# Putting the SP (sync DMA) queue under the manual schedule, with later slots for DMA stores and one more RG-LRU pipeline stage

A Trainium2 kernel in Tile, reviewed for correctness before it was run.

## The reference

~~~python
import math
import jax, jax.numpy as jnp
from jax import lax
import numpy as np
D_MODEL = 1024
BATCH = 1
SEQ = 2048
DEPTH = 1
EXPAND = 2
D_MIX = EXPAND * D_MODEL
D_CONV = D_MIX // 2
D_LRU = D_MIX - D_CONV
N_CONV_HEADS = 8
N_LRU_HEADS = 16
LRU_HEAD_DIM = D_LRU // N_LRU_HEADS
SHORT_CONV_WIDTH = 3
LRU_CONV_WIDTH = 4
RG_LRU_C = 8.0
RMS_EPS = 1e-6
IN_COLS = 4 * D_CONV + 2 * D_LRU
kernel_name = "hymba_shortconv_rglru_hybrid"
def rms_norm(x, g):
    xf = x.astype(jnp.float32)
    xf = xf * lax.rsqrt(jnp.mean(xf * xf, axis=-1, keepdims=True) + RMS_EPS)
    return xf.astype(x.dtype) * g
def headwise_rms_norm(y, n_heads, g):
    b, s, d = y.shape
    yh = y.reshape(b, s, n_heads, d // n_heads).astype(jnp.float32)
    yh = yh * lax.rsqrt(jnp.mean(yh * yh, axis=-1, keepdims=True) + RMS_EPS)
    return yh.reshape(b, s, d).astype(y.dtype) * g
def causal_depthwise_conv(u, w):
    k_width = w.shape[0]
    s = u.shape[1]
    up = jnp.pad(u, ((0, 0), (k_width - 1, 0), (0, 0)))
    out = up[:, 0:s, :] * w[0]
    for k in range(1, k_width):
        out = out + up[:, k:k + s, :] * w[k]
    return out
def short_conv_mixer(b_gate, c_gate, x_in, conv_w):
    return b_gate * causal_depthwise_conv(c_gate * x_in, conv_w)
def _lru_combine(left, right):
    a1, b1 = left
    a2, b2 = right
    return a1 * a2, a2 * b1 + b2
def rg_lru_mixer(x_in, conv_w, conv_b, w_a, b_a, w_i, b_i, lam):
    bsz, s, d = x_in.shape
    u = causal_depthwise_conv(x_in, conv_w) + conv_b
    uh = u.reshape(bsz, s, N_LRU_HEADS, LRU_HEAD_DIM)
    r = jax.nn.sigmoid(jnp.einsum('bshd,hde->bshe', uh, w_a).reshape(bsz, s, d) + b_a)
    i = jax.nn.sigmoid(jnp.einsum('bshd,hde->bshe', uh, w_i).reshape(bsz, s, d) + b_i)
    log_a = RG_LRU_C * r.astype(jnp.float32) * jax.nn.log_sigmoid(lam.astype(jnp.float32))
    a = jnp.exp(log_a)
    mult = jnp.sqrt(-jnp.expm1(2.0 * log_a))
    drive = mult * (i * u).astype(jnp.float32)
    _, h = lax.associative_scan(_lru_combine, (a, drive), axis=1)
    return h.astype(x_in.dtype)
def setup_inputs(seed: int = 0) -> dict:
    key = jax.random.key(seed)
    ks = jax.random.split(key, 16)
    f32 = jnp.float32
    x = jax.random.normal(ks[0], (BATCH, SEQ, D_MODEL), f32)
    ln_g = 1.0 + 0.02 * jax.random.normal(ks[1], (D_MODEL,), f32)
    w_in = jax.random.normal(ks[2], (D_MODEL, IN_COLS), f32) * D_MODEL ** -0.5
    conv_w = jax.random.normal(ks[3], (SHORT_CONV_WIDTH, D_CONV), f32) * SHORT_CONV_WIDTH ** -0.5
    lru_conv_w = jax.random.normal(ks[4], (LRU_CONV_WIDTH, D_LRU), f32) * LRU_CONV_WIDTH ** -0.5
    lru_conv_b = 0.02 * jax.random.normal(ks[5], (D_LRU,), f32)
    w_a = jax.random.normal(ks[6], (N_LRU_HEADS, LRU_HEAD_DIM, LRU_HEAD_DIM), f32) * LRU_HEAD_DIM ** -0.5
    b_a = 0.02 * jax.random.normal(ks[7], (D_LRU,), f32)
    w_i = jax.random.normal(ks[8], (N_LRU_HEADS, LRU_HEAD_DIM, LRU_HEAD_DIM), f32) * LRU_HEAD_DIM ** -0.5
    b_i = 0.02 * jax.random.normal(ks[9], (D_LRU,), f32)
    a_init = jax.random.uniform(ks[10], (D_LRU,), f32, minval=0.9, maxval=0.999)
    lam = jnp.log(a_init) - jnp.log1p(-a_init)
    conv_out_g = 1.0 + 0.02 * jax.random.normal(ks[11], (D_CONV,), f32)
    lru_out_g = 1.0 + 0.02 * jax.random.normal(ks[12], (D_LRU,), f32)
    w_out = jax.random.normal(ks[13], (D_MIX, D_MODEL), f32) * D_MIX ** -0.5
    final_g = 1.0 + 0.02 * jax.random.normal(ks[14], (D_MODEL,), f32)
    return {"x": x, "ln_g": ln_g, "w_in": w_in, "conv_w": conv_w,
            "lru_conv_w": lru_conv_w, "lru_conv_b": lru_conv_b,
            "w_a": w_a, "b_a": b_a, "w_i": w_i, "b_i": b_i, "lam": lam,
            "conv_out_g": conv_out_g, "lru_out_g": lru_out_g,
            "w_out": w_out, "final_g": final_g}
def reference(x, ln_g, w_in, conv_w, lru_conv_w, lru_conv_b, w_a, b_a, w_i, b_i,
              lam, conv_out_g, lru_out_g, w_out, final_g):
    h = x
    for _ in range(DEPTH):
        xn = rms_norm(h, ln_g)
        proj = jnp.einsum('bsd,de->bse', xn, w_in)
        splits = [D_CONV, 2 * D_CONV, 3 * D_CONV, 4 * D_CONV, 4 * D_CONV + D_LRU]
        b_gate, c_gate, x_conv, g_conv, x_lru, g_lru = jnp.split(proj, splits, axis=-1)
        y_conv = short_conv_mixer(b_gate, c_gate, x_conv, conv_w)
        y_conv = headwise_rms_norm(y_conv, N_CONV_HEADS, conv_out_g) * jax.nn.silu(g_conv)
        y_lru = rg_lru_mixer(x_lru, lru_conv_w, lru_conv_b, w_a, b_a, w_i, b_i, lam)
        y_lru = headwise_rms_norm(y_lru, N_LRU_HEADS, lru_out_g) * jax.nn.silu(g_lru)
        y = jnp.concatenate([y_conv, y_lru], axis=-1)
        h = h + jnp.einsum('bse,ed->bsd', y, w_out)
    return rms_norm(h, final_g)
_drawn_inputs = setup_inputs
def setup_inputs(seed=0):
    import zlib
    import numpy as np
    out = dict(_drawn_inputs(seed))
    spreads = {}
    factors = {'ln_g': 2.87,
     'b_a': 8.0,
     'b_i': 8.0,
     'conv_out_g': 32.34,
     'lru_out_g': 32.691,
     'final_g': 8.26,
     'lru_conv_b': 3.058}
    for name, (base, spread) in spreads.items():
        noise = np.random.default_rng([zlib.crc32(name.encode()), seed]).standard_normal(out[name].shape)
        drawn = base * np.exp(spread * noise) if base else spread * noise
        out[name] = __import__('jax').numpy.asarray(drawn.astype(out[name].dtype))
    for name, factor in factors.items():
        out[name] = (out[name] * factor).astype(out[name].dtype)
    return out
~~~

## The kernel before

This version passed the check below.

Parts that the change does not touch are left out, as marked.

~~~python
from contextlib import ExitStack
import numpy as np
import concourse.bass as bass
import concourse.bacc as bacc
import concourse.tile as tile
from concourse import mybir
from concourse.bass_utils import run_bass_kernel_spmd
from concourse.masks import make_identity
from concourse._compat import with_exitstack
F32 = mybir.dt.float32
F32R = mybir.dt.float32r
AF = mybir.ActivationFunctionType
ALU = mybir.AluOpType
P = 128
D = 1024
S = 2048
C = 512
NC = S // C
NB = C // P
KT = D // P
EPS = 1e-6
PE = mybir.EngineType.PE
R = 64
LN_G, CW, LW, LB, BA, BI, CG, LG = 0, 8, 32, 64, 72, 80, 88, 96
NPAR = 104
GB, GC, GX, GG, GLX, GLG = 0, 8, 16, 24, 32, 40
@with_exitstack
def hymba_kernel(ctx: ExitStack, tc: tile.TileContext, x, xt, w_in, par, lamc, w_gate, w_out, final_g, out):
    nc = tc.nc
    tp_ = ctx.enter_context(tc.tile_pool(name="tset", bufs=1))
    sp = ctx.enter_context(tc.tile_pool(name="sset", bufs=7))
    rawp = ctx.enter_context(tc.tile_pool(name="rawp", bufs=8))
    work = ctx.enter_context(tc.tile_pool(name="work", bufs=1))
    const = ctx.enter_context(tc.tile_pool(name="const", bufs=1))
    small = ctx.enter_context(tc.tile_pool(name="small", bufs=1))
    psu = ctx.enter_context(tc.tile_pool(name="psu", bufs=5, space=bass.MemoryType.PSUM))
    pss = ctx.enter_context(tc.tile_pool(name="pss", bufs=2, space=bass.MemoryType.PSUM))
    psn = ctx.enter_context(tc.tile_pool(name="psn", bufs=1, space=bass.MemoryType.PSUM))
    dram = ctx.enter_context(tc.tile_pool(name="dram", bufs=1, space=bass.MemoryType.DRAM))
    yd = [dram.tile([NB, P, 2 * KT, P], F32, name=f"yd{c}") for c in range(NC)]
    rsd = [dram.tile([NB, 3 * KT, P], F32, name=f"rsd{c}") for c in range(NC)]
    rsx = [dram.tile([NB, P], F32, name=f"rsx{c}") for c in range(2)]
    xnd = [dram.tile([KT, P, C], F32, name=f"xnd{c}") for c in range(2)]
    sd = [dram.tile([7, P, 2, C], F32, name=f"sd{n}") for n in range(3 * KT)]
    so = {(ph, m): dram.tile([7, P, 2, C], F32, name=f"so{ph}{m}") for ph in range(2) for m in range(NB)}
    td = {(t, j): dram.tile([4, P, C], F32, name=f"td{t}{j}") for t in (2, 3) for j in range(NB)}
    od = [dram.tile([P, D], F32, name=f"od{b}") for b in range(S // P)]
    def wt(tag, name, n=2 * C, dt=F32, bufs=1):
        return work.tile([P, n], dt, tag=tag, bufs=bufs, name=name)
    IG, O2, HL = 2, 2, 4
    def piece(name):
        return rawp.tile([P, C], F32, tag="raw", name=name)
    def aux(name):
        return small.tile([P, C], F32, tag="aux", bufs=4, name=name)
# ... lines 55 to 57 left out
    for b in range(NB):
        nc.sync.dma_start(x0[b], x[b * P:(b + 1) * P, :])
    pt = const.tile([P, NPAR], F32, name="pt")
    nc.scalar.dma_start(pt, par)
    ident = const.tile([P, P], F32, name="ident")
    make_identity(nc, ident)
    eps = const.tile([P, 1], F32, name="eps")
    nc.vector.memset(eps, EPS)
    warm = const.tile([P, 1], F32, name="warm")
    nc.scalar.activation(out=warm, in_=eps, func=AF.Exp)
    lam = const.tile([P, KT], F32, name="lam")
    nc.scalar.dma_start(lam, lamc)
    sel = const.tile([P, 3 * R], F32R, name="sel")
# ... lines 71 to 74 left out
    inv_hd = const.tile([R, 1], F32, name="inv_hd")
# ... lines 76 to 78 left out
    hx = const.tile([P, KT, 4], F32, name="hx")
    hp = const.tile([P, KT, 2], F32, name="hp")
    hl = const.tile([P, KT], F32, name="hl")
    klam = const.tile([P, KT], F32, name="klam")
    nklam = const.tile([P, KT], F32, name="nklam")
    def make_klam():
        w = [small.tile([P, KT], F32, tag=f"kl{j}", name="kl") for j in range(4)]
        neg, s, s2, acc = w
        nc.vector.tensor_scalar(out=neg, in0=lam, scalar1=-1.0, scalar2=None, op0=ALU.mult)
        nc.vector.tensor_tensor(out=s, in0=lam, in1=neg, op=ALU.min)
# ... lines 89 to 92 left out
        nc.vector.tensor_tensor(out=s, in0=s, in1=acc, op=ALU.mult)
        nc.vector.tensor_tensor(out=s2, in0=s, in1=s, op=ALU.mult)
        nc.vector.tensor_scalar(out=acc, in0=s2, scalar1=1.0 / 15, scalar2=1.0 / 13,
                                op0=ALU.mult, op1=ALU.add)
        for k in (11, 9, 7, 5, 3):
            nc.vector.tensor_tensor(out=acc, in0=acc, in1=s2, op=ALU.mult)
            nc.vector.tensor_scalar(out=acc, in0=acc, scalar1=1.0 / k, scalar2=None, op0=ALU.add)
        nc.vector.tensor_tensor(out=acc, in0=acc, in1=s2, op=ALU.mult)
        nc.vector.tensor_tensor(out=acc, in0=acc, in1=s, op=ALU.mult)
        nc.vector.tensor_tensor(out=acc, in0=acc, in1=s, op=ALU.add)
# ... lines 103 to 115 left out
    def tick():
# ... lines 117 to 123 left out
        if work_on[0] is not None and next(work_on[0], 0) == 0:
            work_on[0] = None
    def tt(out, a, b, op, eng=None):
        (eng or nc.vector).tensor_tensor(out=out, in0=a, in1=b, op=op)
    def low(v, hl, eng=None):
        tt(hl[1], v, hl[0].bitcast(F32), ALU.subtract, eng)
    def s_tile(dst, i):
        t = sp.tile([P, 2, C], F32R, tag="s", name="s")
        dst[i] = (t[:, 0, :], t[:, 1, :])
        return t
    def s_plan(n, r, dst):
        a11, a12, a21, a22 = r
        t, tiles = {}, {}
        def add(i):
            if i == 2:
                t[2] = aux("s1")
                tt(t[2], a21, a22, ALU.add)
            elif i == 1:
                t[1] = aux("s2")
                tt(t[1], t[2], a11, ALU.subtract)
            elif i == 3:
                tt(a21, a11, a21, ALU.subtract)
            else:
                tt(t[1], a12, t[1], ALU.subtract)
        def val(i):
            return {0: a11, 1: t.get(1), 2: t.get(2), 3: a21, 4: a12, 5: t.get(1), 6: a22}[i]
        def hi(i):
            tiles[i] = s_tile(dst, i)
            nc.scalar.copy(dst[i][0], val(i))
        def lo(i, eng=None):
            low(val(i), dst[i], eng)
            if PLAIN <= n < 3 * KT:
                at(2 if eng else 1, lambda: nc.sync.dma_start(sd[n][i], tiles[i].bitcast(F32)))
        g = nc.gpsimd if n < 3 * KT else None
        return [lambda: (add(2), add(1)),
                lambda: (hi(0), lo(0, g), add(3)),
                lambda: hi(1),
                lambda: (hi(3), lo(1)),
                lambda: (hi(2), lo(3), add(5)),
                lambda: (hi(4), lo(4, g), lo(2)),
                lambda: hi(5),
                lambda: (hi(6), lo(6, g), lo(5))]
    def s_loads(src, dst):
        def one(i):
            tile_ = s_tile(dst, i)
            nc.sync.dma_start(tile_.bitcast(F32), src[i])
        return [lambda: None] + [lambda i=i: one(i) for i in ORDER]
    PLAIN = 3
    ORDER = (0, 1, 3, 2, 4, 5, 6)
    def t_tile(dst, i, j):
        hi = tp_.tile([P, C], F32R, tag=f"th{i}{j}", name="th")
        lo = tp_.tile([P, C], F32R, tag=f"tl{i}{j}", name="tl")
        return hi, lo
    class TPrep:
        def __init__(self, j, r, dst):
            self.j, self.r, self.dst, self.t = j, r, dst, {}
        def add(self, i):
            b11, b12, b21, b22 = (self.r.get(n) for n in range(4))
            t = self.t
            if i == 2:
                t[2] = aux("t1")
                tt(t[2], b12, b11, ALU.subtract)
            elif i == 1:
                t[1] = aux("t2")
                tt(t[1], b22, t[2], ALU.subtract)
            elif i == 3:
                tt(b12, b22, b12, ALU.subtract)
            else:
                tt(t[1], b21, t[1], ALU.subtract)
        def whole(self):
            b11, b12, b21, b22 = (self.r[n] for n in range(4))
            self.t = {1: b22, 2: b11, 6: b21}
            for i in (0, 5, 4):
                self.hi(i)
            self.lo(0)
            tt(b11, b12, b11, ALU.subtract)
            self.lo(5)
            tt(b12, b22, b12, ALU.subtract)
            self.hi(2)
            self.hi(3)
            tt(b22, b22, b11, ALU.subtract)
            self.hi(1)
            self.lo(4)
            self.lo(1)
            tt(b21, b21, b22, ALU.subtract)
            self.hi(6, b21)
            self.lo(3)
            self.lo(2)
            self.lo(6, None, b21)
        def val(self, i):
            b11, b12, b21, b22 = (self.r.get(n) for n in range(4))
            return {0: b11, 1: self.t.get(1), 2: self.t.get(2), 3: b12, 4: b21, 5: b22,
                    6: self.t.get(1)}[i]
        def hi(self, i, v=None):
            self.dst[i, self.j] = hl = t_tile(self.dst, i, self.j)
            nc.scalar.copy(hl[0], self.val(i) if v is None else v)
        def lo(self, i, eng=None, v=None):
            low(self.val(i) if v is None else v, self.dst[i, self.j], eng)
    steps = [(kind, 0, k) for k in range(KT) for kind in "lab"]
    steps += [(kind, 1, k) for k in (1, 0, *range(2, KT)) for kind in "lab"]
# ... lines 224 to 230 left out
    def load_z(h, m, zr, wait):
        r = [piece("raw") for _ in range(4)]
        fs = []
        for i in range(2):
# ... lines 235 to 238 left out
            for q in range(2):
                zz = r[2 * i + q].rearrange("p (k t) -> p k t", k=NB)
                zq = z2[:, q * C:(q + 1) * C] if zr else piece("zr")
                k0 = (1 - h) * KT + q * NB
                nc.sync.dma_start(zz, yd[c][b, :, k0:k0 + NB, :])
                zq = zq.rearrange("p (k t) -> p k t", k=NB)
                if h == 1:
                    nc.sync.dma_start(zq, rsd[c][b:b + 1, k0:k0 + NB, :].broadcast_to((P, NB, P)))
                else:
                    nc.sync.dma_start(zq[:64], rsd[c][b:b + 1, k0:k0 + NB, :].broadcast_to((64, NB, P)))
                    k0 += KT
                    nc.sync.dma_start(zq[64:], rsd[c][b:b + 1, k0:k0 + NB, :].broadcast_to((64, NB, P)))
                fs.append(lambda zz=zz, zq=zq: tt(zz, zz, zq, ALU.mult))
        if wait is not None:
# ... lines 253 to 255 left out
    def load_s(n, d=2):
# ... lines 257 to 261 left out
        for i in range(2):
            for q in range(2):
                nc.sync.dma_start(r[2 * i + q], w_in[cols[kind][i] + k, q])
        return r
    hlc = [0]
    def hl_tile(name, n=1):
        hlc[0] += n
        return [wt("hl", name, dt=F32R, bufs=HL) for _ in range(n)]
    def hl_done(n):
        hlc[0] -= n
    place = [0]
# ... lines 273 to 282 left out
    def jobs():
        tjobs = [(t, j) for t in (2, 3) for j in range(NB)]
        for ph, m in ((0, 0), (0, 1), (1, 0), (1, 1), (0, 2), (0, 3)):
            (a11, a12, a21, a22), fs = load_z(ph, m, False, None)
            yield
            yield
            for f in fs[:2]:
                f()
            yield
            for f in fs[2:]:
                f()
            yield
            x_ = aux("s3")
            tt(x_, a11, a21, ALU.subtract)
            tt(a21, a21, a22, ALU.add)
            b = {}
            def blocks():
                if tjobs:
                    b[0] = tjobs.pop(0)
                    b[1] = [piece("traw") for _ in range(4)]
                    for p, src in zip(b[1], w_blocks(*b[0])):
                        nc.sync.dma_start(p, src)
            def sums():
                if b:
                    b11, b12, b21, b22 = b[1]
                    tt(b11, b12, b11, ALU.subtract)
                    tt(b12, b22, b12, ALU.subtract)
            def more():
                if b:
                    b11, b12, b21, b22 = b[1]
                    tt(b22, b22, b11, ALU.subtract)
                    tt(b21, b21, b22, ALU.subtract)
                    for n, v in enumerate((b22, b11, b12, b21)):
                        nc.sync.dma_start(td[b[0]][n], v)
                    b.clear()
            blocks()
            prev = None
            nothing = lambda: None
            items = [(0, a11, lambda: tt(a11, a21, a11, ALU.subtract)), (3, x_, nothing), (2, a21, nothing),
                     (1, a11, nothing), (4, a12, lambda: tt(a12, a12, a11, ALU.subtract)),
                     (6, a22, nothing), (5, a12, nothing)]
            for n, (i, v, after) in enumerate(items):
                if prev:
                    prev()
                    prev = None
                if n in (2, 5):
                    sums()
                if n in (3, 6):
                    more()
                if n == 3:
                    blocks()
                while not may():
                    yield
                t, = hl_tile("so")
                nc.scalar.copy(t[:, 0:C], v)
                def prev(t=t, i=i, v=v, after=after, dst=so[ph, m]):
                    tt(t[:, C:2 * C], v, t[:, 0:C].bitcast(F32), ALU.subtract)
                    after()
                    at(1, lambda: nc.sync.dma_start(
                        dst[i], t.bitcast(F32).rearrange("p (h c) -> p h c", h=2)))
                    at(2, lambda: hl_done(1))
                yield
            prev()
            made.add((ph, m))
    class TParts:
        def __init__(self, t, dst):
            self.t, self.dst, self.r = t, dst, {}
            self.order = [(i, j) for i in ORDER for j in range(2)]
            self.order += [(i, j) for j in (2, 3) for i in ORDER]
            self.loaded = self.split = 0
        def load(self, n):
            for i, j in self.order[self.loaded:n]:
                w = w_blocks(self.t, j)
                src = {0: w[0], 4: w[2], 5: w[3]}.get(i)
                if src is None:
                    src = td[self.t, j][(1, 2, 3, 6).index(i)]
                self.r[i, j] = piece("traw")
                nc.sync.dma_start(self.r[i, j], src)
            self.loaded = max(n, self.loaded)
        def parts(self, n):
            todo = self.order[self.split:n]
            for q in range(0, len(todo), 2):
                for i, j in todo[q:q + 2]:
                    self.dst[i, j] = t_tile(self.dst, i, j)
                    nc.scalar.copy(self.dst[i, j][0], self.r[i, j])
                for i, j in todo[q:q + 2]:
                    low(self.r[i, j], self.dst[i, j])
                self.split += len(todo[q:q + 2])
                self.load(min(28, self.split + 6))
    def load_t(j, r, only=range(4)):
        for n in only:
            i, q = ((0, 0), (0, 1), (1, 1), (1, 0))[n]
            kt = j + i * NB
            r[2 * i + q] = piece("traw")
            nc.sync.dma_start(r[2 * i + q], xnd[q][kt])
    def rstd(rs, ss):
        nc.scalar.activation(out=rs, in_=ss, func=AF.Sqrt, scale=1.0 / D, bias=eps)
        nc.vector.reciprocal(out=rs, in_=rs)
    def norm_rows(b):
        junk = sp.tile([P, D], F32, tag="s", name="junk")
        ss = small.tile([P, 1], F32, tag="ss", bufs=4, name="ss")
        rs = small.tile([P, 1], F32, tag="rs", bufs=4, name="rs")
        nc.scalar.activation(out=junk, in_=x0[b], func=AF.Square, accum_out=ss)
        rstd(rs, ss)
        nc.vector.tensor_scalar(out=x0[b], in0=x0[b], scalar1=rs, scalar2=0.0,
                                op0=ALU.mult, op1=ALU.add)
    def turn(c, kt, dst, act):
        pool, tag = ((pss, "s"), (psu, "u"))[act]
        tp = pool.tile([P, C], F32, tag=tag, name="tp")
        for b in range(NB):
            nc.tensor.transpose(tp[:, b * P:(b + 1) * P], x0[c * NB + b][:, kt * P:(kt + 1) * P], ident)
        g = pt[:, LN_G + kt:LN_G + kt + 1]
        if act:
            nc.scalar.activation(out=dst, in_=tp, func=AF.Copy, scale=g)
        else:
            nc.vector.tensor_scalar(out=dst, in0=tp, scalar1=g, scalar2=None, op0=ALU.mult)
    def second_half():
        rs = [small.tile([P, NB], F32, tag="rs4", bufs=2, name="rs4") for _ in range(2)]
        def rows(c, b, ss):
            t = wt("hl", "xrow", bufs=HL)
            r0 = ((2 + c) * NB + b) * P
            nc.sync.dma_start(t, x[r0:r0 + P, :])
            at(3, lambda: nc.scalar.activation(out=t, in_=t, func=AF.Square, accum_out=ss[:, b:b + 1]))
        def root(c, ss):
            nc.scalar.activation(out=rs[c], in_=ss, func=AF.Sqrt, scale=1.0 / D, bias=eps)
            at(1, lambda: nc.vector.reciprocal(out=rs[c], in_=rs[c]))
            at(2, lambda: nc.sync.dma_start(rsx[c].rearrange("b p -> p b"), rs[c]))
        def cols(c, kt):
            t2 = wt("hl", "xcol", bufs=HL)
            rb, t = t2[:, 0:C], t2[:, C:2 * C]
            nc.sync.dma_start(rb.rearrange("p (b q) -> p b q", b=NB),
                              rsx[c].rearrange("(o b) p -> o b p", o=1).broadcast_to((P, NB, P)))
            nc.sync.dma_start(t, xt[kt * P:(kt + 1) * P, (2 + c) * C:(3 + c) * C])
            at(3, lambda: nc.vector.scalar_tensor_tensor(
                out=t, in0=t, scalar=pt[:, LN_G + kt:LN_G + kt + 1], in1=rb,
                op0=ALU.mult, op1=ALU.mult))
            at(4, lambda: nc.sync.dma_start(xnd[c][kt], t))
        free = [21 * k + s + 2 for k in range(KT) for s in (2, 15, 17, 20) if 21 * k + s > 20]
        ss = [small.tile([P, NB], F32, tag="ss4", bufs=2, name="ss4") for _ in range(2)]
        for c in range(2):
            for b in range(NB):
                at(free.pop(0) - 7, lambda c=c, b=b: rows(c, b, ss[c]))
            at(free[0] - 6, lambda c=c: root(c, ss[c]))
        for c in range(2):
            for kt in range(KT):
                at(free.pop(1) - 7, lambda c=c, kt=kt: cols(c, kt))
    norm_ps = [None, 0]
    normed = []
    def head_norms(h):
        rs = aux("hn")[:R]
        nc.scalar.activation(out=rs, in_=norm_ps[0], func=AF.Sqrt, scale=inv_hd, bias=eps[:R])
        at(1, lambda: nc.vector.reciprocal(out=rs, in_=rs))
        def store():
            for i in range(2):
                nc.sync.dma_start(rsd[2 * h + i].rearrange("b h t -> h b t"),
                                  rs[32 * i:32 * i + 3 * KT, :].rearrange("h (b t) -> h b t", b=NB))
            normed.extend([h] * h)
        at(3, store)
    def head_sums(h, qh, ql, col, row):
        if norm_ps[1] == 0:
            norm_ps[0] = psn.tile([P, C], F32, tag="norm", name="norm_ps")[:R]
        for i in range(2):
            s0 = col - (32 * i + row)
            for q in (qh, ql):
                nc.tensor.matmul(norm_ps[0], sel[:, s0:s0 + R], q[:, i * C:(i + 1) * C],
                                 start=norm_ps[1] == 0, stop=norm_ps[1] == 8 * KT - 1)
                norm_ps[1] += 1
        if norm_ps[1] == 8 * KT:
            norm_ps[1] = 0
            at(1, lambda: head_norms(h))
    def finish(d0, h, kt, y, sil, gain, col, row):
        v = {}
        def f1():
            nc.vector.scalar_tensor_tensor(out=sil, in0=y, scalar=gain, in1=sil,
                                           op0=ALU.mult, op1=ALU.mult)
        def store():
            for i in range(2):
                nc.sync.dma_start(yd[2 * h + i][:, :, kt, :].rearrange("b p t -> p b t"),
                                  sil[:, i * C:(i + 1) * C].rearrange("p (b t) -> p b t", b=NB))
        def f2():
            nc.scalar.activation(out=y, in_=y, func=AF.Square)
            v["qh"], = hl_tile("qh")
            nc.scalar.copy(v["qh"], y)
        def f3():
            v["ql"], = hl_tile("ql")
            tt(v["ql"], y, v["qh"].bitcast(F32), ALU.subtract)
        at(d0, f1)
        at(d0 + 1, store)
        at(d0 + 2, f2)
        at(d0 + 3, f3)
        at(d0 + 6, lambda: head_sums(h, v["qh"], v["ql"], col, row))
        at(d0 + 7, lambda: hl_done(2))
    def silu(g, late=0):
        sg = [None]
        def f1():
            sg[0] = wt("ig", "sg", bufs=IG)
            nc.scalar.activation(out=sg[0], in_=g, func=AF.Sigmoid)
        at(2 + late, f1)
        at(4 + late, lambda: tt(g, g, sg[0], ALU.mult, nc.gpsimd))
    def load_gate_w(k):
        bd = aux("bd")[:, 0:2 * P].rearrange("p (h m) -> p h m", h=2)
        bh = small.tile([P, 2, P], F32R, tag="bh", name="bh")
        bl = small.tile([P, 2, P], F32R, tag="bl", name="bl")
        nc.sync.dma_start(bd, w_gate[k])
        def part():
            nc.gpsimd.tensor_scalar(out=bh, in0=bd, scalar1=1.0, scalar2=0.0, op0=ALU.mult, op1=ALU.add)
            nc.gpsimd.tensor_tensor(out=bl, in0=bd, in1=bh.bitcast(F32), op=ALU.subtract)
        at(3, part)
        return bh, bl
    LO, HI = slice(0, 64), slice(64, P)
    N2 = 2 * C
    def lru(h, k, late=0):
        o1 = wt("o1", "xl", n=N2 + 4)
        g = wt("o2", "gl", bufs=O2)
        if h == 0:
# ... lines 498 to 512 left out
        def sth():
            v["st"] = st = hl_tile("st", 2)
            at(6, lambda: hl_done(2))
            for j, hi in enumerate((LO, HI)):
                nc.scalar.copy(st[j][hi], v["u"][hi])
        def stl():
            st = v["st"]
            for j, (hi, lo) in enumerate(((LO, HI), (HI, LO))):
                tt(st[j][lo], v["u"][hi], st[j][hi].bitcast(F32), ALU.subtract)
        def gates(i):
            sl = slice(i * C, (i + 1) * C)
            if i == 0:
                v["r"], v["i"] = wt("r", "r"), wt("ig", "i", bufs=IG)
            v["ps"] = ps = []
            for j in range(2):
                ps.append(pss.tile([P, C], F32, tag="s", name="gate"))
                for n in range(2):
                    nc.tensor.matmul(ps[j], v["gw"][n][:, j, :], v["st"][j][:, sl],
                                     start=(n == 0), stop=(n == 1))
        def sigs(i):
            sl = slice(i * C, (i + 1) * C)
            for j, (hi, lo) in enumerate(((LO, HI), (HI, LO))):
                for g_, src, bias in ((v["r"], hi, BA), (v["i"], lo, BI)):
                    nc.scalar.activation(out=g_[hi, sl], in_=v["ps"][j][src], func=AF.Sigmoid,
                                         bias=pt[src, bias + k:bias + k + 1])
        def s0():
            tt(v["u"], v["i"], v["u"], ALU.mult)
        def s1():
            v["T"] = wt("ig", "T", bufs=IG)
            nc.scalar.activation(out=v["T"], in_=v["r"], func=AF.Tanh, scale=nklam[:, k:k + 1])
            nc.scalar.activation(out=v["r"], in_=v["r"], func=AF.Exp, scale=klam[:, k:k + 1])
        def s2():
            nc.scalar.activation(out=v["T"], in_=v["T"], func=AF.Sqrt)
        def s3():
            nc.vector.scalar_tensor_tensor(out=v["u"], in0=v["r"], scalar=1.0, in1=v["u"],
                                           op0=ALU.add, op1=ALU.mult)
        def s4():
            tt(v["u"], v["T"], v["u"], ALU.mult)
        def s5():
            r = v["r"]
            init = 0.0 if h == 0 else hl[:, k:k + 1]
            nc.vector.tensor_tensor_scan(out=r, data0=r, data1=v["u"], initial=init,
                                         op0=ALU.mult, op1=ALU.add)
            if h == 0:
                nc.vector.tensor_copy(hl[:, k:k + 1], r[:, N2 - 1:N2])
        def out_():
            finish(0, h, KT + k, v["r"], g, pt[:, LG + k:LG + k + 1], 2 * R, KT + k)
        def gw():
            v["gw"] = load_gate_w(k)
        def put(which, bank, other):
            dst = {11: o1[:, 4:4 + C], 12: o1[:, 4 + C:4 + N2], 21: g[:, 0:C], 22: g[:, C:N2]}[which]
            combine(dst, bank, other)
            if which == 12:
                at(1, c0)
                at(2, lambda: cj(1), lambda: cj(2), keep, gw)
                at(3, lambda: cj(3))
                for slots, *fs in ((5, sth), (6, stl), (8, lambda: gates(0)), (9, lambda: sigs(0)),
                                   (10, lambda: gates(1)), (11, lambda: sigs(1)), (12, s1, s0),
                                   (13, s2, s3), (14, s4), (15, s5), (16, out_)):
                    at(slots + late, *fs)
            if which == 21:
                silu(g, late)
        return put
    def combine(dst, bank, other):
        if other is None:
            nc.scalar.copy(dst, bank)
        else:
            tt(dst, bank, other, ALU.add)
    tcur = {}
    def conv_a(h, k):
        p = wt("o1", "p", n=N2 + 4)
        xx = {}
        if h == 0:
            at(4, lambda: nc.gpsimd.memset(p[:, 2:4], 0.0))
        else:
            at(4, lambda: nc.scalar.copy(p[:, 2:4], hp[:, k, :]))
        cw = [pt[:, CW + 8 * j + k:CW + 8 * j + k + 1] for j in range(3)]
        def m1():
            tcur["t"] = wt("t", "t")
            nc.scalar.activation(out=tcur["t"], in_=p[:, 2:2 + N2], func=AF.Copy, scale=cw[0])
        def mj(j):
            nc.vector.scalar_tensor_tensor(out=tcur["t"], in0=p[:, 2 + j:2 + j + N2], scalar=cw[j],
                                           in1=tcur["t"], op0=ALU.mult, op1=ALU.add)
        def keep():
            if h == 0:
                nc.scalar.copy(hp[:, k, :], p[:, 2 + N2:4 + N2])
# ... lines 599 to 622 left out
            elif which == 12:
                tt(other, bank, other, ALU.add)
                tt(t[:, C:N2], other, t[:, C:N2], ALU.mult)
            else:
                combine(g[:, 0:C] if which == 21 else g[:, C:N2], bank, other)
            if which == 21:
                silu(g)
                finish(6, h, k, t, g, pt[:, CG + k:CG + k + 1], R, k)
        return put
    fg = [None]
    def outp(ph, m):
        ob = [wt("o2", "ob", bufs=O2) for _ in range(2)]
        xr = {}
        if ph == 1 and m == 0:
            fg[0] = wt("t", "fg")
            nc.sync.dma_start(fg[0], final_g.rearrange("(o d) -> o d", o=1).broadcast_to((P, D)))
        def load():
            for i in range(2):
                tb = 2 * m + i
                xr[i] = wt("ig", "xr", bufs=IG)
                nc.sync.dma_start(xr[i], x[tb * P:(tb + 1) * P, :] if ph == 0 else od[tb])
        at(6 if m == 0 else 3, load)
        last = ph == 1 and m == KT - 1
        def fin(i):
            tb = 2 * m + i
            if ph == 0:
                at(1, lambda: tt(xr[i], xr[i], ob[i], ALU.add))
                at(2, lambda: nc.sync.dma_start(od[tb], xr[i]))
                return
            ss = small.tile([P, 2], F32, tag="ss", bufs=4, name="ss")
            rs = small.tile([P, 1], F32, tag="rs", bufs=4, name="rs")
            def f1():
                nc.scalar.activation(out=xr[i], in_=ob[i], func=AF.Square, accum_out=rs)
                nc.scalar.activation(out=rs, in_=rs, func=AF.Sqrt, scale=1.0 / D, bias=eps)
            def f2():
                nc.vector.reciprocal(out=rs, in_=rs)
                nc.vector.scalar_tensor_tensor(out=ob[i], in0=ob[i], scalar=rs, in1=fg[0],
                                               op0=ALU.mult, op1=ALU.mult)
                nc.sync.dma_start(out[tb * P:(tb + 1) * P, :], ob[i])
            if last and i == 1:
                for d in (1, 0):
                    ds_ = slice(d * C, (d + 1) * C)
                    nc.scalar.activation(out=xr[i][:, ds_], in_=ob[i][:, ds_], func=AF.Square,
                                         accum_out=ss[:, d:d + 1])
                tt(rs, ss[:, 0:1], ss[:, 1:2], ALU.add)
                rstd(rs, rs)
                for d in range(2):
                    ds_ = slice(d * C, (d + 1) * C)
                    nc.vector.scalar_tensor_tensor(out=ob[i][:, ds_], in0=ob[i][:, ds_], scalar=rs,
                                                   in1=fg[0][:, ds_], op0=ALU.mult, op1=ALU.mult)
                    (nc.sync, nc.scalar)[d].dma_start(out[tb * P:(tb + 1) * P, ds_], ob[i][:, ds_])
                return
            if last:
                tt(ob[i], ob[i], xr[i], ALU.add)
                f1()
                f2()
                return
            at(1, lambda: tt(ob[i], ob[i], xr[i], ALU.add))
            at(3, f1)
            at(4, f2)
        def put(which, bank, other):
            i, d = which // 10 - 1, which % 10 - 1
            ds_ = slice(d * C, (d + 1) * C)
            if last and i == 1 and d == 0:
                tt(xr[i][:, ds_], xr[i][:, ds_], other, ALU.add)
                combine(ob[i][:, ds_], bank, xr[i][:, ds_])
            else:
                combine(ob[i][:, ds_], bank, other)
                if last and i == 1:
                    tt(ob[i][:, ds_], ob[i][:, ds_], xr[i][:, ds_], ALU.add)
            if which == 12:
                fin(0)
# ... lines 695 to 697 left out
    def mm(bank, S_, T_, i, j, start, stop, more=False, k=None):
        sh, sl = S_[i]
        th, tl = T_[i if k is None else k, j]
        js = slice(j * P, (j + 1) * P)
        for n, (a, b) in enumerate(((sh, th), (sh, tl), (sl, th))):
            nc.tensor.matmul(bank, a[:, js], b, start=start and n == 0, stop=stop and n == 2,
                             skip_group_check=more)
    def bank(s=False):
        if s:
            return pss.tile([P, C], F32, tag="s", name="bank")
        return psu.tile([P, C], F32, tag="u", name="bank")
    def sm(tag):
        return small.tile([P, C], F32, tag=tag, name=tag)
    N = len(steps)
    T = {}
    Sn = {}
    plan = {}
    consumer = {"l": lru, "a": conv_a, "b": conv_b, "o": outp}
    def load_next(n, d=2):
        if n < N:
            Sn[n] = {}
            kind, h, k = steps[n]
            src = None
            if kind == "o":
                src = so[h, k] if (h, k) in made else None
            elif h == 1 and k > 0:
                src = sd[3 * k + "lab".index(kind)]
            plan[n] = s_loads(src, Sn[n]) if src is not None else s_plan(n, load_s(n, d), Sn[n])
    def prep(n, s):
        if n < N:
            plan[n][s]()
    ENG = mybir.EngineType
    g = nc.gpsimd
    with tc.manual_schedule(engines={ENG.PE, ENG.Activation, ENG.DVE, ENG.Pool}):
        make_klam()
        Wr = [load_s(0)]
        for b in range(NB, 2 * NB):
            nc.sync.dma_start(x0[b], x[b * P:(b + 1) * P, :])
        Wr.append(load_s(1))
        for b in range(NB):
            norm_rows(b)
        Sp = [{} for _ in range(PLAIN)]
        def s_hi(m, i, cast=None):
            s_tile(Sp[m], i)
            if cast is None:
                nc.scalar.copy(Sp[m][i][0], Wr[m][i])
            else:
                cast(out=Sp[m][i][0], in_=Wr[m][i])
        def s_lo(m, i, eng=None):
            low(Wr[m][i], Sp[m][i], eng)
        tr = [{} for _ in range(NB)]
        Tp = [TPrep(j, tr[j], T) for j in range(NB)]
        raw0 = [wt("hl", "traw", bufs=HL) for _ in range(NB)]
        def first(j):
            for i in range(2):
                tr[j][2 * i] = raw0[j][:, i * C:(i + 1) * C]
                turn(0, j + i * NB, tr[j][2 * i], i)
        for i in range(3):
            s_hi(0, i)
        s_lo(0, 0, g)
        s_lo(0, 2, g)
# ... lines 759 to 778 left out
        def second(j):
            for n, tag in ((1, "tl6"), (3, "th6")):
                tr[j][n] = tp_.tile([P, C], F32, tag=f"{tag}{j}", name="traw")
# ... lines 782 to 809 left out
        def bit(j):
            b11, b12, b21, b22 = (tr[j][n] for n in range(4))
            def split(i, v, eng=None):
                T[i, j] = t_tile(T, i, j)
                nc.scalar.copy(T[i, j][0], v)
                low(v, T[i, j], eng)
            return [lambda: tt(b11, b12, b11, ALU.subtract),
                    lambda: (tt(b12, b22, b12, ALU.subtract), split(2, b11, g)),
                    lambda: tt(b22, b22, b11, ALU.subtract),
                    lambda: (split(1, b22), last(j))]
        t6 = {}
        def last(j):
# ... lines 822 to 829 left out
        def plain(m, order, after):
            cc = {}
            for s, which in enumerate(order):
                cc[which] = bank()
                aa, (ku, kl) = (0, 2)[which // 10 - 1], ((0, 4), (3, 5))[which % 10 - 1]
# ... lines 835 to 879 left out
        for n in range(PLAIN, N):
            kind, h, k = steps[n]
            S_ = Sn[n]
# ... lines 883 to 933 left out
            for s in range(8 if new or last else 7):
# ... lines 935 to 983 left out
                if s == 1:
                    if pend is not None:
                        S6, B, put0, u20 = pend
                        alone = B is None
                        if alone:
                            B = bank()
# ... lines 990 to 1016 left out
            if new:
                T = T2
# ... lines 1019 to 1022 left out
_OUT_SHAPE = (1, S, D)
# ... lines 1024 to 1026 left out
def kernel(**inputs):
# ... lines 1028 to 1050 left out
    for name, v in host.items():
        v = np.ascontiguousarray(v)
        arrays[f"in_{name}_dram"] = v
        args.append(nc.dram_tensor(f"in_{name}_dram", v.shape, mybir.dt.from_np(v.dtype),
                                   kind="ExternalInput").ap())
    args.append(nc.dram_tensor("out_0_dram", (S, D), F32, kind="ExternalOutput").ap())
    with tile.TileContext(nc) as tc:
        hymba_kernel(tc, *args)
    r = run_bass_kernel_spmd(nc, [arrays], core_ids=[0])
    return r.results[0]["out_0_dram"].reshape(_OUT_SHAPE)
~~~

## The change

The change adds `ENG.SP` to `tc.manual_schedule`, so that DMAs issued on the sync queue keep the order in which the slot pipeline writes them. Because an in-order queue stalls on a store whose data is not ready, the stores to `sd`, `td`, `so`, `rsx`, `xnd`, `yd` and `od` are moved one or two slots later. The RG-LRU chain splits the Tanh and Exp activations over two slots (`s1`, `s1b`) and moves what follows back by one slot.

~~~diff
--- before.py
+++ after.py
@@ -152,9 +152,9 @@
             nc.scalar.copy(dst[i][0], val(i))
         def lo(i, eng=None):
             low(val(i), dst[i], eng)
             if PLAIN <= n < 3 * KT:
-                at(2 if eng else 1, lambda: nc.sync.dma_start(sd[n][i], tiles[i].bitcast(F32)))
+                at(3 if eng else 2, lambda: nc.sync.dma_start(sd[n][i], tiles[i].bitcast(F32)))
         g = nc.gpsimd if n < 3 * KT else None
         return [lambda: (add(2), add(1)),
                 lambda: (hi(0), lo(0, g), add(3)),
                 lambda: hi(1),
@@ -311,10 +311,10 @@
                 if b:
                     b11, b12, b21, b22 = b[1]
                     tt(b22, b22, b11, ALU.subtract)
                     tt(b21, b21, b22, ALU.subtract)
-                    for n, v in enumerate((b22, b11, b12, b21)):
-                        nc.sync.dma_start(td[b[0]][n], v)
+                    to = td[b[0]]
+                    at(2, lambda: [nc.sync.dma_start(to[n], v) for n, v in enumerate((b22, b11, b12, b21))])
                     b.clear()
             blocks()
             prev = None
             nothing = lambda: None
@@ -337,11 +337,11 @@
                 nc.scalar.copy(t[:, 0:C], v)
                 def prev(t=t, i=i, v=v, after=after, dst=so[ph, m]):
                     tt(t[:, C:2 * C], v, t[:, 0:C].bitcast(F32), ALU.subtract)
                     after()
-                    at(1, lambda: nc.sync.dma_start(
+                    at(2, lambda: nc.sync.dma_start(
                         dst[i], t.bitcast(F32).rearrange("p (h c) -> p h c", h=2)))
-                    at(2, lambda: hl_done(1))
+                    at(3, lambda: hl_done(1))
                 yield
             prev()
             made.add((ph, m))
     class TParts:
@@ -405,9 +405,9 @@
             at(3, lambda: nc.scalar.activation(out=t, in_=t, func=AF.Square, accum_out=ss[:, b:b + 1]))
         def root(c, ss):
             nc.scalar.activation(out=rs[c], in_=ss, func=AF.Sqrt, scale=1.0 / D, bias=eps)
             at(1, lambda: nc.vector.reciprocal(out=rs[c], in_=rs[c]))
-            at(2, lambda: nc.sync.dma_start(rsx[c].rearrange("b p -> p b"), rs[c]))
+            at(3, lambda: nc.sync.dma_start(rsx[c].rearrange("b p -> p b"), rs[c]))
         def cols(c, kt):
             t2 = wt("hl", "xcol", bufs=HL)
             rb, t = t2[:, 0:C], t2[:, C:2 * C]
             nc.sync.dma_start(rb.rearrange("p (b q) -> p b q", b=NB),
@@ -415,9 +415,9 @@
             nc.sync.dma_start(t, xt[kt * P:(kt + 1) * P, (2 + c) * C:(3 + c) * C])
             at(3, lambda: nc.vector.scalar_tensor_tensor(
                 out=t, in0=t, scalar=pt[:, LN_G + kt:LN_G + kt + 1], in1=rb,
                 op0=ALU.mult, op1=ALU.mult))
-            at(4, lambda: nc.sync.dma_start(xnd[c][kt], t))
+            at(5, lambda: nc.sync.dma_start(xnd[c][kt], t))
         free = [21 * k + s + 2 for k in range(KT) for s in (2, 15, 17, 20) if 21 * k + s > 20]
         ss = [small.tile([P, NB], F32, tag="ss4", bufs=2, name="ss4") for _ in range(2)]
         for c in range(2):
             for b in range(NB):
@@ -466,9 +466,9 @@
         def f3():
             v["ql"], = hl_tile("ql")
             tt(v["ql"], y, v["qh"].bitcast(F32), ALU.subtract)
         at(d0, f1)
-        at(d0 + 1, store)
+        at(d0 + 2, store)
         at(d0 + 2, f2)
         at(d0 + 3, f3)
         at(d0 + 6, lambda: head_sums(h, v["qh"], v["ql"], col, row))
         at(d0 + 7, lambda: hl_done(2))
@@ -539,8 +539,9 @@
             tt(v["u"], v["i"], v["u"], ALU.mult)
         def s1():
             v["T"] = wt("ig", "T", bufs=IG)
             nc.scalar.activation(out=v["T"], in_=v["r"], func=AF.Tanh, scale=nklam[:, k:k + 1])
+        def s1b():
             nc.scalar.activation(out=v["r"], in_=v["r"], func=AF.Exp, scale=klam[:, k:k + 1])
         def s2():
             nc.scalar.activation(out=v["T"], in_=v["T"], func=AF.Sqrt)
         def s3():
@@ -567,9 +568,9 @@
                 at(2, lambda: cj(1), lambda: cj(2), keep, gw)
                 at(3, lambda: cj(3))
                 for slots, *fs in ((5, sth), (6, stl), (8, lambda: gates(0)), (9, lambda: sigs(0)),
                                    (10, lambda: gates(1)), (11, lambda: sigs(1)), (12, s1, s0),
-                                   (13, s2, s3), (14, s4), (15, s5), (16, out_)):
+                                   (13, s1b), (14, s2, s3), (15, s4), (16, s5), (17, out_)):
                     at(slots + late, *fs)
             if which == 21:
                 silu(g, late)
         return put
@@ -646,9 +647,9 @@
         def fin(i):
             tb = 2 * m + i
             if ph == 0:
                 at(1, lambda: tt(xr[i], xr[i], ob[i], ALU.add))
-                at(2, lambda: nc.sync.dma_start(od[tb], xr[i]))
+                at(3, lambda: nc.sync.dma_start(od[tb], xr[i]))
                 return
             ss = small.tile([P, 2], F32, tag="ss", bufs=4, name="ss")
             rs = small.tile([P, 1], F32, tag="rs", bufs=4, name="rs")
             def f1():
@@ -727,9 +728,9 @@
         if n < N:
             plan[n][s]()
     ENG = mybir.EngineType
     g = nc.gpsimd
-    with tc.manual_schedule(engines={ENG.PE, ENG.Activation, ENG.DVE, ENG.Pool}):
+    with tc.manual_schedule(engines={ENG.PE, ENG.Activation, ENG.DVE, ENG.Pool, ENG.SP}):
         make_klam()
         Wr = [load_s(0)]
         for b in range(NB, 2 * NB):
             nc.sync.dma_start(x0[b], x[b * P:(b + 1) * P, :])
~~~

## The check

The check is the build for the chip, then a run in the instruction-level simulator with its race detector on. The run must end, and the outputs must be finite and agree with the reference within bounds. The ways it can end:

A. it passes
B. a data race: two accesses to the same memory (SBUF, PSUM or DRAM) that nothing orders, a PSUM bank conflict among them
C. a semaphore race: a wait that different increments can meet, or an increment or clear that is not ordered with a wait and can change what the wait sees
D. deadlock or hang: instructions wait on each other for ever, whether the build finds the cycle, the simulator stops, or the run times out
E. NaN or inf turns up in an output or on the way
F. wrong values: finite, but they differ from the reference by more than the check allows
G. a read of memory that was never written or still holds another tile's data, or an access out of bounds
H. the build refuses the kernel: no space, an operand or instruction that the hardware rules do not allow, or a check of the builder such as low-precision accumulation
I. the chip stops the program with an error

## The review, before the run

**What changes in kind.** Before, SP was outside `manual_schedule`, so a load that found no free slot could be held while a later store on SP went first. Now SP is in program order. A load that needs a slot held by a store written later on SP waits on its own queue. Each tag that SP loads into therefore needs its live tiles counted in program order.

**Tag "raw" (`rawp`, bufs=8), in `jobs()`: least trusted.**
- `load_z(ph, m, False, None)` takes 4 `raw` and 4 `zr` pieces. The multiplies `fs` release the four `zr`.
- `blocks()` then loads 4 `traw`. The eight slots now hold a11, a12, a21, a22 and b11, b12, b21, b22.
- At n == 3, `more()` runs and then, in the same tick, `if n == 3: blocks()` loads four more pieces.
- The old `more()` wrote its `td` stores at once, ahead of those loads. The new one writes `at(2, lambda: [nc.sync.dma_start(to[n], v) ...])`, so the four stores come two ticks after the loads on SP. None of the b slots can be released until the four loads have issued.

The four loads must therefore live on the slots of the a pieces:
- a21 is free: its last reader is item 2, whose `prev()` has just run.
- a11 becomes free in the `after` of item 4.
- a22 becomes free after item 5.
- a12 becomes free only after item 6, `(5, a12, nothing)`.

So the fourth load needs item 6 to run with SP stopped. Each item takes `hl_tile("so")` from tag "hl", with HL = 4, and that tile is released by its `so` store on SP. Item 2's `prev()` runs in the tick of the loads, and its store is `at(2, ...)`, hence behind them. The stores of items 3, 4 and 5 are later still. Items 2 to 5 fill all four hl slots, so the ACT copy for item 6 cannot get one.

The cycle is: SP load → a12 or a `td` store → item 6's copy → an hl slot → a `so` store behind the load on SP. If item 1's store is also still behind, the third load already sticks. Extra waiting in `may()` cannot help, since `more()` and `blocks()` share a tick. `tjobs` starts with eight entries, so the first job already takes two blocks.

**Same tag, end of a job.** `more()` at n == 6 leaves four `td` stores pending for two ticks. If `may()` does not wait, the next `load_z` loads eight pieces one tick later. Four slots are free, and early multiplies release zq pieces, but the last zq load finds four zz and four unstored b pieces. That is a second possible self-wait.

**Checked and found sound.**
- `sd` stores: tile 6 is split in slot 2 of its step and stored by slot 5; its product is at slot 1 of the next step, or at slot 7 before a new set. The "s" slots are reused after the product, so the later store adds no hold.
- `so` reads: `made` is set up to two ticks before the last store is written, but `s_loads` reads entry 5 several slots later. DRAM order is kept.
- `rsx`: root(1) runs at relative slot 61 and stores at 64; the first `cols` is at 73.
- `xnd`: the last store moves from relative slot 148 to 149; `load_t` belongs to the second half, though its exact call is not shown.
- LRU: `s0` reads `i` at 12, `s1b` rewrites `r` in place after Tanh has read it, `s3` follows Exp, and the scan follows `s4`. The arithmetic is unchanged. `T` holds an "ig" slot one slot longer, while `i` ends at 12.
- The `more()` lambda captures `to` and the pieces as locals, so `b.clear()` does no harm.
- No new PSUM tile, shape or dtype; the `has_written` grouping is untouched.

Races are unlikely, since Tile still derives the semaphores. The build should stop with no instruction able to proceed.

A 5%, B 1%, C 1%, D 89%, E 0.5%, F 1%, G 1%, H 1%, I 0.5%

Forecast: D.

## The result

The version deadlocked.

~~~text
DeadlockException: Deadlock detected!
Tile traw_6119 (needed by I-6123, InstDMACopy from kernel.py::304) is waiting for a slot of tag 'raw' of pool 'rawp' (bufs=8); all of that tag's slots are held by raw_5763, raw_5765, traw_5861, traw_5862, traw_5863, traw_5864, traw_6117, traw_6118.
Tile so_6228 (needed by I-6229, InstTensorCopy from kernel.py::337) is waiting for a slot of tag 'hl' of pool 'work' (bufs=4); all of that tag's slots are held by so_6091, so_6125, so_6180, so_6205.
If the tiles on a line above must be live at the same time, raise bufs= for their tag or give some of them another tag.
  line 1058, in kernel: with tile.TileContext(nc) as tc:
~~~

## The repair

A later version passed the same check. Against the failing version:

~~~diff
--- before.py
+++ after.py
@@ -307,49 +307,50 @@
                     b11, b12, b21, b22 = b[1]
                     tt(b11, b12, b11, ALU.subtract)
                     tt(b12, b22, b12, ALU.subtract)
             def more():
                 if b:
                     b11, b12, b21, b22 = b[1]
                     tt(b22, b22, b11, ALU.subtract)
                     tt(b21, b21, b22, ALU.subtract)
                     to = td[b[0]]
-                    at(2, lambda: [nc.sync.dma_start(to[n], v) for n, v in enumerate((b22, b11, b12, b21))])
+                    at(1, lambda: [nc.sync.dma_start(to[n], v) for n, v in enumerate((b22, b11, b12, b21))])
                     b.clear()
             blocks()
             prev = None
             nothing = lambda: None
             items = [(0, a11, lambda: tt(a11, a21, a11, ALU.subtract)), (3, x_, nothing), (2, a21, nothing),
                      (1, a11, nothing), (4, a12, lambda: tt(a12, a12, a11, ALU.subtract)),
                      (6, a22, nothing), (5, a12, nothing)]
             for n, (i, v, after) in enumerate(items):
                 if prev:
                     prev()
                     prev = None
-                if n in (2, 5):
+                if n in (1, 5):
                     sums()
-                if n in (3, 6):
+                if n in (2, 6):
                     more()
-                if n == 3:
+                if n == 4:
                     blocks()
                 while not may():
                     yield
                 t, = hl_tile("so")
                 nc.scalar.copy(t[:, 0:C], v)
                 def prev(t=t, i=i, v=v, after=after, dst=so[ph, m]):
                     tt(t[:, C:2 * C], v, t[:, 0:C].bitcast(F32), ALU.subtract)
                     after()
                     at(2, lambda: nc.sync.dma_start(
                         dst[i], t.bitcast(F32).rearrange("p (h c) -> p h c", h=2)))
                     at(3, lambda: hl_done(1))
                 yield
             prev()
             made.add((ph, m))
+            yield
     class TParts:
         def __init__(self, t, dst):
             self.t, self.dst, self.r = t, dst, {}
             self.order = [(i, j) for i in ORDER for j in range(2)]
             self.order += [(i, j) for j in (2, 3) for i in ORDER]
             self.loaded = self.split = 0
         def load(self, n):
             for i, j in self.order[self.loaded:n]:
                 w = w_blocks(self.t, j)
@@ -626,67 +627,70 @@
                 tt(t[:, C:N2], other, t[:, C:N2], ALU.mult)
             else:
                 combine(g[:, 0:C] if which == 21 else g[:, C:N2], bank, other)
             if which == 21:
                 silu(g)
                 finish(6, h, k, t, g, pt[:, CG + k:CG + k + 1], R, k)
         return put
     fg = [None]
     def outp(ph, m):
-        ob = [wt("o2", "ob", bufs=O2) for _ in range(2)]
+        ob = [wt("hl", "ob", bufs=HL) for _ in range(2)]
         xr = {}
         if ph == 1 and m == 0:
             fg[0] = wt("t", "fg")
             nc.sync.dma_start(fg[0], final_g.rearrange("(o d) -> o d", o=1).broadcast_to((P, D)))
-        def load():
-            for i in range(2):
-                tb = 2 * m + i
-                xr[i] = wt("ig", "xr", bufs=IG)
-                nc.sync.dma_start(xr[i], x[tb * P:(tb + 1) * P, :] if ph == 0 else od[tb])
-        at(6 if m == 0 else 3, load)
+        def load(i):
+            tb = 2 * m + i
+            xr[i] = wt("ig", "xr", bufs=IG) if i == 0 else wt("o2", "xr", bufs=O2)
+            nc.sync.dma_start(xr[i], x[tb * P:(tb + 1) * P, :] if ph == 0 else od[tb])
         last = ph == 1 and m == KT - 1
+        at(2 if last else 5, lambda: load(0))
+        at(2 if last else 6, lambda: load(1))
         def fin(i):
             tb = 2 * m + i
             if ph == 0:
                 at(1, lambda: tt(xr[i], xr[i], ob[i], ALU.add))
                 at(3, lambda: nc.sync.dma_start(od[tb], xr[i]))
                 return
             ss = small.tile([P, 2], F32, tag="ss", bufs=4, name="ss")
             rs = small.tile([P, 1], F32, tag="rs", bufs=4, name="rs")
             def f1():
                 nc.scalar.activation(out=xr[i], in_=ob[i], func=AF.Square, accum_out=rs)
                 nc.scalar.activation(out=rs, in_=rs, func=AF.Sqrt, scale=1.0 / D, bias=eps)
             def f2():
                 nc.vector.reciprocal(out=rs, in_=rs)
                 nc.vector.scalar_tensor_tensor(out=ob[i], in0=ob[i], scalar=rs, in1=fg[0],
                                                op0=ALU.mult, op1=ALU.mult)
+            def f3():
                 nc.sync.dma_start(out[tb * P:(tb + 1) * P, :], ob[i])
             if last and i == 1:
                 for d in (1, 0):
                     ds_ = slice(d * C, (d + 1) * C)
                     nc.scalar.activation(out=xr[i][:, ds_], in_=ob[i][:, ds_], func=AF.Square,
                                          accum_out=ss[:, d:d + 1])
                 tt(rs, ss[:, 0:1], ss[:, 1:2], ALU.add)
                 rstd(rs, rs)
                 for d in range(2):
                     ds_ = slice(d * C, (d + 1) * C)
                     nc.vector.scalar_tensor_tensor(out=ob[i][:, ds_], in0=ob[i][:, ds_], scalar=rs,
                                                    in1=fg[0][:, ds_], op0=ALU.mult, op1=ALU.mult)
                     (nc.sync, nc.scalar)[d].dma_start(out[tb * P:(tb + 1) * P, ds_], ob[i][:, ds_])
                 return
             if last:
                 tt(ob[i], ob[i], xr[i], ALU.add)
                 f1()
                 f2()
+                f3()
                 return
             at(1, lambda: tt(ob[i], ob[i], xr[i], ALU.add))
             at(3, f1)
             at(4, f2)
+            at(5, f3)
         def put(which, bank, other):
             i, d = which // 10 - 1, which % 10 - 1
             ds_ = slice(d * C, (d + 1) * C)
             if last and i == 1 and d == 0:
                 tt(xr[i][:, ds_], xr[i][:, ds_], other, ALU.add)
                 combine(ob[i][:, ds_], bank, xr[i][:, ds_])
             else:
                 combine(ob[i][:, ds_], bank, other)
                 if last and i == 1:
~~~

## Which parts matter

Each of these was run through the same check:

- the repair without its part at lines 316 to 316 (from `at(2, lambda: [nc.sync.dma_start(to[n], v) for n, v in enumerate((b22,`) of the failing version: passed the check
- only the part of the repair at lines 328 to 332 (from `if n in (2, 5):`) of the failing version: deadlocked ("DeadlockException: Deadlock detected! / Tile zr_6267 (needed by I-6269, InstDMACopy from kernel.py::248) is waiting for a slot of tag 'raw' of pool 'rawp' (bufs=8); all of that tag's slots are held by raw_6251, raw_6252, raw_6253, raw_6254, traw_6147, traw_6148, traw_6149, traw_6150. / If the tiles on a line above must be live at the same time, raise bufs= for their tag or give some of them another tag.")
- the repair without its part at lines 347 to 635 (from `class TParts:`) of the failing version: deadlocked ("DeadlockException: Deadlock detected! / Tile ob_8871 (needed by I-9069, InstTensorTensor from kernel.py::127) is waiting for a slot of tag 'o2' of pool 'work' (bufs=2); all of that tag's slots are held by ob_8870, xr_8985. / Tile u2_9136 (needed by I-9137, InstTensorCopy from kernel.py::1010) is waiting for a slot of tag 'u2' (without tag= or offset=, a tile's tag is its name) of pool 'small' (bufs=1); all of that tag's slots are held by u2_9054.")
- the repair without its part at lines 640 to 647 (from `def load():`) of the failing version: deadlocked ("DeadlockException: Deadlock detected! / Tile xr_9121 (needed by I-9122, InstDMACopy from kernel.py::645) is waiting for a slot of tag 'ig' of pool 'work' (bufs=2); all of that tag's slots are held by xr_8985, xr_9119. / If the tiles on a line above must be live at the same time, raise bufs= for their tag or give some of them another tag.")
- the repair without its part at lines 680 to 684 (from `return`) of the failing version: produced NaN or inf ("output 0 (1, 2048, 1024): relative error nan (under 2e-2 is asked for); farthest at (0, 0, 0): nan for 0.26630687713623047; 1966080 of 2097152 elements are not finite")
- only the part of the repair at lines 316 to 316 (from `at(2, lambda: [nc.sync.dma_start(to[n], v) for n, v in enumerate((b22,`) of the failing version: deadlocked, as before

## Why

**The ordering rule.** With `ENG.SP` added to `tc.manual_schedule`, DMAs on the sync queue keep the order in which the code issues them, an `at(...)` entry counting at the tick in which it runs. A load that needs a slot now blocks every store written after it on that queue.

**Placing the load.** Indices below are the `n` of `enumerate(items)`. Four new pieces `traw_6117` to `traw_6120` take loads I-6121 to I-6124, and the next number is `so_6125`. The first `blocks()` of the same job accounts for `traw_5861` to `traw_5864`, so the stuck call is the one under `if n == 3`, and `so_6125` is the tile of n = 3. The stuck instruction I-6123 is the third load.

**Who holds "raw".** In code order:
- `more()` runs just before these loads, but its `td` stores are `at(2, ...)`. They stand after the loads on SP, so the four old b pieces keep their slots.
- a21 and a11 do become free: `traw_6117` and `traw_6118` have slots. If the a pieces are numbered consecutively, `raw_5763` and `raw_5765` are a12 and a22.
- The last reader of a22 is the subtract in `prev()` for n = 5, written in the pass for n = 6. On DVE it stands behind the `sums()` of n = 5, whose `tt(b12, b22, b12, ALU.subtract)` reads `traw_6120`. That load is I-6124, behind I-6123 on SP.
- The last readers of a12 belong to n = 6. Its copy I-6229 needs `so_6228`.

**Who holds "hl".** `so_6091`, `so_6125`, `so_6180` and `so_6205` are n = 2 to 5. The store of n = 2 is queued by the `prev()` that runs just before the loads and lands two ticks after them. The later stores follow.

Every slot the third load could use is therefore released only by work that depends on SP passing that load. The tool lists only slot waits, so the DVE wait is read from the code.

**What removes it.** The part at 328 to 332 moves `more()` to n = 2 and `blocks()` to n = 4, so the `td` stores precede the loads on SP. No `bufs=` was raised; the order is cured.

Applied alone, that part stops at `zr_6267`, needed by I-6269. Counting four raw tiles and then one zr tile and three DMAs per piece, this is the first of the two loads into the last zq of the next `load_z`. It meets four zz pieces and four b pieces whose stores are still behind it. Either `at(1, ...)` at line 316 or the `yield` after `made.add` appears to cure this. The repair passes without 316. Without 347 to 635, which by its range seems to hold the `yield`, no "raw" wait appears. Alone, 316 cures nothing.

**A second stop, in `outp`.** Without 640 to 647, `xr_9121` waits for "ig", held by `xr_8985` and `xr_9119`. The likely reason is that loads of new `xr` tiles precede, on SP, the store that frees the earlier one; the failing version has the same "ig" allocation. Without 347 to 635, `ob` and `xr` share "o2" and it deadlocks there, partly a product of the half repair.

**The NaN run.** Without 680 to 684 nothing calls `f3`, which now holds the output DMA. 1966080 elements are 15 of the 16 row blocks; the last has its own store. This is unrelated to the fault.

**Not concerned.** The delays of `sd`, `yd`, `rsx` and `xnd` and the `s1b` split are untouched by the repair and named by no message.

**Not settled.** No run shows whether the failing version with only the `jobs()` parts repaired would stop in `outp`. Nor is the `yield` tested by itself.

## On a chip

The build stops at `with tile.TileContext(nc) as tc:`, so no program reaches the chip. The same queue orders, if emitted, would leave SP, ACT and DVE waiting on one another for ever; this rests on the code and on the Trainium skill's "Debugging Trainium Hangs", which lists unsatisfiable waits as a cause of hangs.

## The review in hindsight

The forecast was right. The deciding step was to put `blocks()` at n == 3 ahead of the delayed `td` stores on SP, and then to count eight "raw" slots and four "hl" slots in that order. "Items 2 to 5 fill all four hl slots" matches the tool's list. The second suspicion, "the last zq load finds four zz and four unstored b pieces", is what the run with only lines 328 to 332 showed.

One step was off: "a22 becomes free after item 5" made the fourth load the stuck one, and it was the third. The review did not follow DVE in order. The `sums()` at n == 5 reads the second block's b22, which is still unloaded, and stands ahead of a22's subtract. Its alternative reason for the third load, item 1's store, does not hold, since item 1's tile is not among the holders.

`outp` was not examined. It also loads tiles on SP (`xr`) and, for ph == 0, frees them by a store on SP that the change moved to `at(3, ...)`, and runs of partial repairs deadlock there.

## What to carry to other kernels

When a DMA queue is put into program order, go through each tag it loads into and check that the stores which free its slots are issued before the load, counting deferred stores at the tick in which they run. Moving a store later, to avoid a stall, can carry it past the load that needs its slot. Follow the compute queues in order as well: a slot's last reader may stand behind an instruction that waits for the blocked load. After the first deadlock is cured, repeat the count for the other tags, since the partial repairs here stopped on other tags and at another load of the same tag.
